# A change to a kernel

A Trainium2 kernel in raw Bass. Each change is traced through the code before it is run; then its result is given, and at the end why.

## The inputs

From the reference program:

~~~python
D_MODEL = 1024
BATCH = 1
SEQ = 256
DEPTH = 2
CHUNK = 64
Q_BLOCK = 128
N_A_LAYERS = DEPTH // 2
N_B_LAYERS = DEPTH - N_A_LAYERS
DIFF_HEAD_DIM = 64
DIFF_V_DIM = 2 * DIFF_HEAD_DIM
DIFF_HEADS = D_MODEL // DIFF_V_DIM
DIFF_WIDTH = DIFF_HEADS * DIFF_V_DIM
MLA_NOPE_DIM = 128
MLA_ROPE_DIM = 64
MLA_V_DIM = 128
MLA_HEADS = D_MODEL // MLA_V_DIM
MLA_Q_RANK = 384
MLA_KV_RANK = 256
ROPE_BASE = 10000.0
N_EXPERTS = 32
N_GROUPS = 8
TOP_K = 2
EXPERT_FF = 256
NORM_EPS = 1e-5
DEEPNORM_ALPHA = (2 * DEPTH) ** 0.25
DEEPNORM_BETA = (8 * DEPTH) ** -0.25
kernel_name = 'hybrid_diffattn_mla_moe_deepnorm'
_drawn_inputs = setup_inputs
def setup_inputs(seed: int = 0) -> dict:
    key = jax.random.key(seed)
    ks = jax.random.split(key, 19)
    d = D_MODEL
    def nrm(k, shape, scale):
        return jax.random.normal(k, shape, dtype=jnp.float32) * scale
    return {
        'x': nrm(ks[0], (BATCH, SEQ, d), 1.0),
        'diff_w_qkv': nrm(ks[1], (N_A_LAYERS, d, 3 * DIFF_WIDTH), d ** -0.5),
        'diff_lambda': nrm(ks[2], (N_A_LAYERS, 4, DIFF_HEAD_DIM), 0.1),
        'diff_subln_g': 1.0 + nrm(ks[3], (N_A_LAYERS, DIFF_V_DIM), 0.01),
        'diff_w_o': nrm(ks[4], (N_A_LAYERS, DIFF_WIDTH, d), DEEPNORM_BETA * DIFF_WIDTH ** -0.5),
        'mla_w_kv_a': nrm(ks[5], (d, MLA_KV_RANK + MLA_ROPE_DIM), d ** -0.5),
        'mla_kv_norm_g': 1.0 + nrm(ks[6], (MLA_KV_RANK,), 0.01),
        'mla_w_kv_b': nrm(ks[7], (MLA_KV_RANK, MLA_HEADS * (MLA_NOPE_DIM + MLA_V_DIM)), MLA_KV_RANK ** -0.5),
        'mla_w_q_a': nrm(ks[8], (N_B_LAYERS, d, MLA_Q_RANK), d ** -0.5),
        'mla_q_norm_g': 1.0 + nrm(ks[9], (N_B_LAYERS, MLA_Q_RANK), 0.01),
        'mla_w_q_b': nrm(ks[10], (N_B_LAYERS, MLA_Q_RANK, MLA_HEADS * (MLA_NOPE_DIM + MLA_ROPE_DIM)), MLA_Q_RANK ** -0.5),
        'mla_w_o': nrm(ks[11], (N_B_LAYERS, MLA_HEADS * MLA_V_DIM, d), DEEPNORM_BETA * (MLA_HEADS * MLA_V_DIM) ** -0.5),
        'router_w': nrm(ks[12], (d, N_EXPERTS), d ** -0.5),
        'router_b': nrm(ks[13], (N_EXPERTS,), 0.01),
        'moe_w_gate': nrm(ks[14], (DEPTH, N_EXPERTS, d, EXPERT_FF), d ** -0.5),
        'moe_w_up': nrm(ks[15], (DEPTH, N_EXPERTS, d, EXPERT_FF), d ** -0.5),
        'moe_w_down': nrm(ks[16], (DEPTH, N_EXPERTS, EXPERT_FF, d), DEEPNORM_BETA * EXPERT_FF ** -0.5),
        'ln_g': 1.0 + nrm(ks[17], (DEPTH, 2, d), 0.01),
        'ln_b': nrm(ks[18], (DEPTH, 2, d), 0.01),
    }
def setup_inputs(seed=0):
    import zlib
    import numpy as np
    out = dict(_drawn_inputs(seed))
    spreads = {}
    factors = {'diff_subln_g': 8.0, 'mla_kv_norm_g': 8.0, 'mla_q_norm_g': 8.0}
    for name, (base, spread) in spreads.items():
        noise = np.random.default_rng([zlib.crc32(name.encode()), seed]).standard_normal(out[name].shape)
        drawn = base * np.exp(spread * noise) if base else spread * noise
        out[name] = jnp.asarray(drawn.astype(out[name].dtype))
    for name, factor in factors.items():
        out[name] = (out[name] * factor).astype(out[name].dtype)
    return out
~~~

## The kernel

This version passes the check below. Parts that the changes do not touch are left out, as marked.

~~~python
import math
from contextlib import ExitStack
import numpy as np
# ... lines 4 to 9 stand in the diff
ACT = mybir.ActivationFunctionType
AX = mybir.AxisListType
P = 128
SEQ = 256
TT = SEQ // P
D = 1024
KD = D // P
# ... lines 17 to 19 left out
HEADS = 8
# ... lines 21 to 24 left out
EXPERTS, GROUPS, FF = 32, 8, 256
# ... lines 26 to 28 left out
PAIRS = EXPERTS // 2
SLOTS = 3
KEY = 1024
NSLOT = 2 * SEQ
BIG = 1e30
GU = KD * FF
DN = (FF // P) * D
SLOT = 4 * GU + 2 * DN
CONST = {}
# ... lines 38 to 42 left out
CONSTS = _at
# ... lines 44 to 75 left out
class Phase:
    def __init__(self, sems, totals, layer):
        self.sems, self.totals, self.layer = sems, totals, layer
    def __getitem__(self, name):
        return self.sems[name]
    def __call__(self, name, n):
        return self.sems[name], n + self.layer * self.totals[name]
def build(nc, consts, x, diff_w_qkv, diff_lambda, diff_subln_g, diff_w_o, mla_w_kv_a, mla_kv_norm_g, mla_w_kv_b,
          mla_w_q_a, mla_q_norm_g, mla_w_q_b, mla_w_o, router_w, router_b, moe_w_gate, moe_w_up, moe_w_down,
          ln_g, ln_b, out):
# ... lines 86 to 97 stand in the diff
        ones_b = sb("ones_b", [P, P], BF16)
        zeros_b = sb("zeros_b", [P, 512], BF16)
        rb = sb("router_b_sb", [P, EXPERTS])
        eps = sb("eps", [P, 1])
# ... lines 102 to 107 stand in the diff
        ln_sd = sb("ln_sd", [P, TT])
        ln_rstd = sb("ln_rstd", [P, TT])
        ln_nb = sb("ln_neg_mean_rstd", [P, TT])
        small = sb("small", [P, 64])
        offs = sb("window_offsets", [P, ROUNDS * EXPERTS + 2], I32)
        ident, ones = (cst[:, slice(*CONST[n])] for n in ("ident", "ones"))
# ... lines 114 to 117 left out
        tri_f = work[:, 8064:8192]
        psum = ctx.enter_context(nc.psum_tensor("psum", [P, 8, 512], F32))
# ... lines 120 to 122 left out
        kT = work[:, 4096:6144].rearrange("p (h t) -> p h t", h=HEADS)
# ... lines 124 to 129 left out
        lam_in = scratch[:, 0:256].rearrange("p (i d) -> p i d", i=4)
# ... lines 131 to 145 left out
        qr_raw = xT[:, 0:4, :].rearrange("p a b -> p (a b)").rearrange("p (t h d) -> p t h d", t=TT, h=HEADS)
        qr_rot = xT[:, 4:8, :].rearrange("p a b -> p (a b)").rearrange("p (t h d) -> p t h d", t=TT, h=HEADS)
        cqT = scratch[:, 0:768].rearrange("p (k t) -> p k t", k=QR // P)
        ckvT = scratch[:, 768:1280].rearrange("p (k t) -> p k t", k=KVR // P)
        krT2 = scratch[:, 1280:1536]
        rope_tmp = scratch[:, 1536:1792].rearrange("p (h d) -> p h d", h=HEADS)
# ... lines 152 to 165 stand in the diff
        diag = scratch[:, 768:1792].rearrange("p (t q n) -> p t q n", t=TT, q=4)
        logit_T = scratch[0:EXPERTS, 0:256]
        iota = scratch[:, 256:768]
# ... lines 169 to 173 left out
        def slot_gu(s, j):
            a = s * SLOT + j * 2 * GU
            return ring[:, a:a + 2 * GU].rearrange("p (u k f) -> p u k f", u=2, k=KD)
        def slot_dn(s, j):
# ... lines 178 to 183 stand in the diff
        ld_wo_a = sem("ld_wo_a")
        ld_kva, ld_qa, ld_qb, ld_kvb, ld_wo_b = (sem(n) for n in ("ld_kva", "ld_qa", "ld_qb", "ld_kvb", "ld_wo_b"))
# ... lines 186 to 192 stand in the diff
        totals = {"sc_ps": 2 * HEADS, "sc_read": 2 * HEADS, "mx_ready": 2 * HEADS, "e_ready": 4 * HEADS,
                  "r_ready": HEADS, "e1_scaled": 2 * HEADS, "p_ready": 2 * HEADS, "pt_ps": HEADS, "pt_sb": HEADS,
                  "o_ps": HEADS, "o_sb": HEADS}
        sems = {n: sem(n) for n in totals}
        at = [Phase(sems, totals, l) for l in range(2)]
# ... lines 198 to 211 stand in the diff
                  "g_ready": PAIRS, "c_ps": PAIRS, "sum_ps": 1}
        sems = {n: sem("moe_" + n) for n in totals}
        mo = [Phase(sems, totals, l) for l in range(2)]
        uses = [len(range(s, PAIRS, SLOTS)) for s in range(SLOTS)]
# ... lines 216 to 234 left out
        def overflows(eng, l):
            eng.wait_ge(*mo[l]("offs_ready", 1))
            n = eng.value_load(offs[0:1, ROUNDS * EXPERTS:ROUNDS * EXPERTS + 1], min_val=0, max_val=SEQ)
            return n > WIN
        def routing():
            c, at_ = {}, 0
# ... lines 241 to 248 left out
        def rotate(eng, link, dst, src, t, tmp, heads):
            shape = [P, heads, 32]
# ... lines 251 to 261 left out
        def _(sp):
            sp.dma_start(cst[:, :], consts[:, 0:CONSTS]).then_inc(ld_cst, 16)
            for t in range(TT):
                sp.dma_start(xs[:, t, :], x[0, t * P:(t + 1) * P, :]).then_inc(ld_x[t], 16)
# ... lines 266 to 288 stand in the diff
            def load_router(l):
                sp.wait_ge(*at[l]("o_ps", HEADS))
# ... lines 291 to 298 stand in the diff
                with sp.If(overflows(sp, l)):
                    sp.wait_ge(*mo[l]("y_ps", PAIRS))
# ... lines 301 to 310 left out
                    sp.wait_ge(ov[l]["y_ps"], PAIRS * (ROUNDS - 1))
            sp.wait_ge(qkv_ps, 12)
            load_pair(0, 0, 0)
            load_pair(0, 1, 1)
            sp.wait_ge(*at[0]("sc_ps", 2 * HEADS))
            load_ln(0)
            load_router(0)
# ... lines 318 to 336 stand in the diff
            load_router(1)
            sp.wait_ge(wo_ps[1], 4)
            load_pair(1, 2, 2)
            moe(1)
            overflow(1)
            sp.wait_ge(*mo[1]("xg_ready", 2 * PAIRS))
            load_ln(3)
            for t in range(TT):
                sp.wait_ge(*ln[3](("x_dve", "x_pool")[t], 1))
                sp.dma_start(out[0, t * P:(t + 1) * P, :], xs[:, t, :]).then_inc(out_done, 16)
            sp.wait_ge(out_done, 16 * TT)
        @block.tensor
        def _(pe):
# ... lines 350 to 362 stand in the diff
                    for c in range(2):
                        for h in range(HEADS):
                            last = mm(psum[:, 2 * t + c, :], oT[:, h, t * P:(t + 1) * P],
                                      w[:, h, c * 512:(c + 1) * 512], h == 0, h == HEADS - 1)
                        last.then_inc(wo_ps[l], 1)
            def diff_attention():
# ... lines 369 to 395 left out
                def scores(h):
                    if h >= 2:
                        pe.wait_ge(*s("sc_read", 2 * (h - 1)))
                    for c in range(2):
                        bank = psum[:, 2 * (h % 2) + c, :]
                        mm(bank[:, 0:P], qz[:, h, c, 0:P], kT[:, h, 0:P], True, True)
                        mm(bank[:, P:3 * P], qz[:, h, c, P:SEQ], kT[:, h, :], True, True).then_inc(s["sc_ps"], 1)
# ... lines 403 to 410 left out
                def values(h):
# ... lines 412 to 418 left out
                    mm(bank[:, P:SEQ], aT[:, 2 * P:3 * P], v[:, 1, hv], False, True).then_inc(s["o_ps"], 1)
# ... lines 420 to 435 left out
            def mla_attention():
# ... lines 437 to 470 left out
                for g in range(12):
# ... lines 472 to 483 left out
                    else:
                        t, half = (g - 8) // 2, (g - 8) % 2
# ... lines 486 to 510 left out
                def scores(h):
# ... lines 512 to 517 left out
                    mm(bank[:, P:3 * P], qrz[:, h, P:SEQ], krT2, False, True).then_inc(s["sc_ps"], 1)
# ... lines 519 to 526 left out
                def values(h):
# ... lines 528 to 533 left out
                    mm(bank[:, P:SEQ], v[:, 1, hv], pT[:, SEQ:3 * P], False, True).then_inc(s["o_ps"], 1)
# ... lines 535 to 540 left out
                    values(h)
                pe.wait_ge(*s("o_sb", HEADS))
# ... lines 543 to 551 stand in the diff
                    last = mm(psum[0:EXPERTS, 0, 0:SEQ], rw[:, k, :], xT[:, k, :], k == 0, k == KD - 1)
                last.then_inc(m["lgt_ps"], 1)
# ... lines 554 to 562 left out
                mm(rank[:, 0:32], tri_b[:, :], chosen[:, 0, :], True, True)
                mm(rank[:, 32:64], tri_b[:, :], chosen[:, 1, :], True, False)
# ... lines 565 to 574 stand in the diff
                pe.wait_ge(*m("sort_dve", 1))
                for t in range(TT):
                    last = mm(psum[:, t, :], ones, diag[:, t, :, :].rearrange("p q n -> p (q n)"), True, True)
                last.then_inc(m["row_ps"], 1)
                pe.wait_ge(*m("sort_act", 4))
# ... lines 580 to 606 left out
                def pair(i, s, first=False):
                    prev = (s + SLOTS - 1) % SLOTS
                    pe.wait_ge(*m("xg_ready", i * 2 + 2))
# ... lines 610 to 612 left out
                    up(s, s).then_inc(m["gu_ps"], 1)
# ... lines 614 to 626 left out
                    down(s).then_inc(m["y_ps"], 1)
# ... lines 628 to 637 left out
                pe.wait_ge(*m("y_act", PAIRS))
                pe.wait_ge(*m("y_dve", PAIRS))
                pe.wait_ge(*m("g_ready", PAIRS))
                combine(s, 0)
                combine(s, 1).then_inc(m["c_ps"], 1)
                with pe.If(overflows(pe, l)):
                    o = ov[l]
                    pe.sem_inc(o["free"], 1)
                    def step(i, r, n):
# ... lines 647 to 652 left out
                        down(0).then_inc(o["y_ps"], 1)
# ... lines 654 to 659 left out
                for b in range(4):
                    last = mm(psum[:, b, :], zeros_b[:, 0:P], zeros_b[:, :], False, True)
# ... lines 662 to 669 stand in the diff
        def _(act):
            chain = Chain(act, act_chain)
# ... lines 672 to 686 stand in the diff
                act.wait_ge(lam_ready, 2)
                act.activation(lam_dot, lam_dot, ACT.Exp).then_inc(lam_exp, 1)
# ... lines 689 to 698 left out
                for g in (8, 10):
                    act.wait_ge(qkv_ps, g + 1)
                    c = (g - 8) // 2
                    act.copy(v[:, 0, c * 512:(c + 1) * 512], psum[:, g % 8, :]).then_inc(qkv_act, 1)
# ... lines 703 to 706 left out
                part = (slice(0, P), slice(P, 3 * P))
# ... lines 708 to 714 left out
                def scale_second(h):
                    act.wait_ge(*s("r_ready", h + 1))
                    for q in range(2):
                        e = lg[:, h % 2, 1, part[q]]
                        act.activation(e, e, ACT.Copy, scale=nlr[:, h % 2, q:q + 1]).then_inc(s["e1_scaled"], 1)
                def out(h):
                    act.wait_ge(*s("o_ps", h + 1))
                    act.copy(o_sb[:, h, :], psum[:, 6 + h % 2, 0:SEQ]).then_inc(s["o_sb"], 1)
# ... lines 723 to 730 left out
                ss, sd = small[:, 32:48], small[:, 48:64]
                act.wait_ge(ss_ready, 1)
                act.activation(sd, ss, ACT.Sqrt, scale=1.0 / P, bias=eps[:, :]).then_inc(sd_ready, 1)
                for b in (0, 2):
                    act.wait_ge(ot_ps, b + 1)
                    act.activation(oT[:, 2 * b:2 * b + 2, :], psum[:, 4 + b, :].rearrange("p (h t) -> p h t", h=2),
                                   ACT.Copy, scale=subg[:, :]).then_inc(ot_sb, 1)
            def mla_attention():
                act_xt(2)
                ss, sd = small[:, 0:4], small[:, 4:8]
                for i, (bank, n) in enumerate(((2, QR), (3, QR), (0, KVR), (1, KVR))):
                    act.wait_ge(mq["a_ps"], i + 1)
                    chain(act.activation(sq_junk[:, 0:n], psum[:, bank, 0:n], ACT.Square, accum_out=ss[:, i:i + 1]))
                    act.activation(sd[:, i:i + 1], ss[:, i:i + 1], ACT.Sqrt, scale=1.0 / n, bias=eps[:, :])\
                       .then_inc(mq["sd"], 1)
                act.wait_ge(mq["ct_ps"], 1)
                act.activation(cqT[:, 0, :], psum[:, 4, 0:SEQ], ACT.Copy, scale=qg[:, 0:1]).then_inc(mq["ct_sb"], 1)
                act.activation(cqT[:, 1, :], psum[:, 4, SEQ:], ACT.Copy, scale=qg[:, 1:2]).then_inc(mq["ct_sb"], 1)
# ... lines 749 to 753 left out
                for g in range(0, 12, 2):
# ... lines 755 to 762 left out
                    else:
                        act.wait_ge(mq["krt_ps"], 1)
                        act.copy(v[:, (g - 8) // 2, 0:512], src).then_inc(mq["b_act"], 1)
                for b in range(2):
                    act.wait_ge(mq["qt_ps"], b + 1)
                    src = psum[0:ROPE, (7, 4)[b], :].rearrange("p (h t) -> p h t", h=2)
                    act.copy(qrz[0:ROPE, 4 * b:4 * b + 4:2, :], src).then_inc(mq["qt_sb"], 1)
# ... lines 770 to 778 left out
                def out(h):
                    act.wait_ge(*s("o_ps", h + 1))
                    act.copy(oT[:, h, :], psum[:, 4 + h % 2, 0:SEQ]).then_inc(s["o_sb"], 1)
                exps(0)
                for h in range(HEADS):
# ... lines 784 to 789 left out
                    act.copy(pT, psum[:, 2 + h % 2, 0:3 * P]).then_inc(s["pt_sb"], 1)
                out(HEADS - 1)
            def moe(l):
                m = mo[l]
# ... lines 794 to 799 stand in the diff
                act.wait_ge(*m("row_ps", 1))
                for t in range(TT):
                    act.copy(gate_row[:, :, t * P:(t + 1) * P],
                             psum[:, t, 2 * P:4 * P].rearrange("p (j n) -> p j n", j=2)).then_inc(m["row_sb_a"], 1)
                def pair(i, s, first=False):
                    act.wait_ge(*m("gu_ps", i + 1))
# ... lines 806 to 809 left out
                    if not first:
                        act.wait_ge(*m("y_ps", i))
                    act.copy(hT, psum[:, 7, 0:FF].rearrange("p (k c) -> p k c", k=2)).then_inc(m["ht_sb"], 1)
                    act.wait_ge(*m("y_ps", i + 1))
                    if not first:
                        act.wait_ge(*m("c_ps", i))
                    act.copy(y_sb[:, 0:512], psum[:, 4, :]).then_inc(m["y_act"], 1)
                pair(0, 0, True)
                for_pairs_1_up(act, pair)
                with act.If(overflows(act, l)):
                    o = ov[l]
                    def step(i, r, n):
                        act.wait_ge(o["gu"], n + 1)
                        act.activation(act_s, psum[:, 6, 0:FF], ACT.Silu).then_inc(o["s"], 1)
                        act.wait_ge(o["ht_ps"], n + 1)
                        act.copy(hT, psum[:, 7, 0:FF].rearrange("p (k c) -> p k c", k=2)).then_inc(o["ht_sb"], 1)
# ... lines 826 to 833 stand in the diff
            layer_norm(2)
            moe(1)
            layer_norm(3)
        @block.vector
        def _(dve):
            chain = Chain(dve, dve_chain)
# ... lines 840 to 863 stand in the diff
            def prepare():
                dve.memset(zeros_b[:, :], 0.0).then_inc(cast_ready, 1)
                dve.memset(eps[:, :], EPS).then_inc(lam_ready, 1)
                dve.wait_ge(ld_cst, 16)
# ... lines 868 to 874 stand in the diff
                dve.tensor_reduce(lam_dot, lam_prod, AX.X, ALU.add).then_inc(lam_ready, 1)
                dve.wait_ge(lam_exp, 1)
                chain(dve.tensor_tensor(nlam[:, :], lam_dot[:, 1:2], lam_dot[:, 0:1], ALU.subtract))
                chain(dve.tensor_scalar(nlam[:, :], nlam[:, :], LAMBDA_INIT, None, ALU.subtract))
                chain(dve.tensor_scalar(subg[:, :], subg[:, :], 1.0 - LAMBDA_INIT, None, ALU.mult))
                for g in (1, 3):
                    dve.wait_ge(qkv_ps, g + 1)
                    for c in range(2):
                        rows = slice(c * DH, (c + 1) * DH)
                        dve.tensor_scalar(qz[rows, 2 * g:2 * g + 2, c, :],
                                          psum[rows, g, :].rearrange("p (h t) -> p h t", h=2), DH ** -0.5, None,
                                          ALU.mult).then_inc(qkv_dve, 1)
# ... lines 887 to 918 left out
                def probabilities(h):
                    dve.wait_ge(*s("e1_scaled", 2 * (h + 1)))
                    for q, part in enumerate((slice(0, P), slice(P, 3 * P))):
                        dve.scalar_tensor_tensor(out=lg[:, h % 2, 0, part], in0=lg[:, h % 2, 0, part],
                                                 scalar=rec[:, h % 2, q, 0:1], in1=lg[:, h % 2, 1, part],
                                                 op0=ALU.mult, op1=ALU.add).then_inc(s["p_ready"], 1)
# ... lines 925 to 938 left out
                ss, sd = small[:, 32:48], small[:, 48:64]
# ... lines 940 to 946 left out
                dve.reciprocal(small[:, 32:48], sd).then_inc(rs_ready, 1)
                dve.wait_ge(rs_ready, 1)
                o4 = o_sb[:, 0:4, :].rearrange("p h (q d) -> p h q d", q=2)
                dve.tensor_tensor(o4, o4, rs[:, 0:4, :].unsqueeze(3).broadcast_to([P, 4, 2, P]), ALU.mult)\
                   .then_inc(on_dve, 1)
                for b in (1, 3):
                    dve.wait_ge(ot_ps, b + 1)
                    dve.tensor_scalar(oT[:, 2 * b:2 * b + 2, :], psum[:, 4 + b, :].rearrange("p (h t) -> p h t", h=2),
# ... lines 955 to 960 stand in the diff
                    chain(dve.reciprocal(rstd[:, i:i + 1], sd[:, i:i + 1]))
                    dst = c_q[:, i, :] if i < 2 else c_kv[:, i - 2, :]
                    dve.tensor_scalar(dst, psum[:, bank, 0:n], rstd[:, i:i + 1], None, ALU.mult)\
# ... lines 964 to 967 left out
                dve.tensor_scalar(cqT[:, 2, :], psum[:, 5, 0:SEQ], qg[:, 2:3], None, ALU.mult).then_inc(mq["ct_sb"], 1)
# ... lines 969 to 977 left out
                for g in range(1, 12, 2):
# ... lines 979 to 984 left out
                    if g < 4:
                        dve.tensor_scalar(qnT[:, 2 * g:2 * g + 2, :], src.rearrange("p (h t) -> p h t", h=2), MLA_SCALE,
                                          None, ALU.mult).then_inc(mq["b_dve"], 1)
# ... lines 988 to 995 left out
                dve.tensor_copy(krT2, psum[:, 6, 0:SEQ]).then_inc(mq["krt_sb"], 1)
# ... lines 997 to 1014 left out
                def probabilities(h):
                    dve.wait_ge(*s("e_ready", 2 * (h + 1)))
                    chain(dve.reciprocal(rec[:, h % 2, :], sums[:, h % 2, :]))
                    for q, part in enumerate((slice(0, P), slice(P, 3 * P))):
                        dve.tensor_scalar(mlg[:, h % 2, part], mlg[:, h % 2, part], rec[:, h % 2, q:q + 1], None,
                                          ALU.mult).then_inc(s["p_ready"], 1)
# ... lines 1021 to 1023 left out
                    if h + 1 < HEADS:
                        logits(h + 1)
                    probabilities(h)
# ... lines 1027 to 1032 stand in the diff
                both = TT * EXPERTS
                def tt(dst, a, b, op):
                    chain(dve.tensor_tensor(dst, a, b, op))
# ... lines 1036 to 1067 left out
                    chain(dve.tensor_reduce(c["k1"], te(c["e1"]), AX.X, ALU.max))
# ... lines 1069 to 1072 left out
                dve.tensor_tensor(c["chosen"], oh[:, 0], oh[:, 1], ALU.add).then_inc(m["m_ready"], 1)
                kg = small[:, 0:8].rearrange("p (q t) -> p q t", q=4)
                slot = small[:, 8:12].rearrange("p (j t) -> p j t", j=2)
                total = small[:, 12:14]
                prod = c["prod"].rearrange("p (j n) -> p j n", j=2)
# ... lines 1078 to 1080 left out
                    chain(dve.tensor_reduce(dst, c["prod"].rearrange("p (j t e) -> p j t e", j=2, t=TT), AX.X, ALU.add))
# ... lines 1082 to 1101 left out
                tt(te(c["start"]), te(rank), per_tile(start, EXPERTS), ALU.add)
                pick(slot, c["start"])
                tt(te(c["rank"]), te(rank), per_tile(ekey, EXPERTS), ALU.add)
                tt(prod, oh2, c["rank"].unsqueeze(1).broadcast_to([P, 2, both]), ALU.mult)
                dve.tensor_reduce(kg[:, 0:2, :], c["prod"].rearrange("p (j t e) -> p j t e", j=2, t=TT), AX.X, ALU.add)\
# ... lines 1107 to 1115 stand in the diff
                    dve.tensor_copy(xsT[:, k, 0:NSLOT], psum[:, k, :]).then_inc(m["sort_dve"], 1)
                dve.wait_ge(*m("row_ps", 1))
                dve.wait_ge(*m("row_sb_a", TT))
                for t in range(TT):
                    dve.tensor_scalar(key_row[:, :, t * P:(t + 1) * P],
                                      psum[:, t, 0:2 * P].rearrange("p (j n) -> p j n", j=2), rowc, None,
                                      ALU.subtract).then_inc(m["row_sb_d"], 1)
                dve.wait_ge(*m("row_sb_d", TT))
                def weights(i, r, buf, part, ready, n):
                    at_ = ecol[:, bass.ds(i + r * PAIRS, 1)]
                    dve.scalar_tensor_tensor(out=comb[:, buf, :], in0=key_row[:, 0, :], scalar=at_,
                                             in1=gate_row[:, 0, :], op0=ALU.is_equal, op1=ALU.mult).then_inc(part, 1)
                    dve.scalar_tensor_tensor(out=g_tmp, in0=key_row[:, 1, :], scalar=at_,
                                             in1=gate_row[:, 1, :], op0=ALU.is_equal, op1=ALU.mult).then_inc(part, 1)
                    dve.wait_ge(part, n * 2 + 2)
                    dve.tensor_tensor(comb[:, buf, :], comb[:, buf, :], g_tmp, ALU.add).then_inc(ready, 1)
                def pair(i, s, first=False):
# ... lines 1133 to 1135 left out
                    dve.tensor_tensor(h_sb, psum[:, 6, FF:2 * FF], act_s, ALU.mult).then_inc(m["h_ready"], 1)
# ... lines 1137 to 1139 left out
                    dve.wait_ge(*m("y_ps", i + 1))
# ... lines 1141 to 1145 left out
                with dve.If(overflows(dve, l)):
                    o = ov[l]
                    dve.wait_ge(*m("c_ps", PAIRS))
                    def step(i, r, n):
                        dve.wait_ge(o["free"], n + 1)
                        dve.wait_ge(o["s"], n + 1)
                        dve.tensor_tensor(h_sb, psum[:, 6, FF:2 * FF], act_s, ALU.mult).then_inc(o["h"], 1)
                        weights(i, r, 0, o["g_part"], o["g"], n)
                        dve.wait_ge(o["y_ps"], n + 1)
# ... lines 1155 to 1160 left out
            layer_norm(1, lambda t: dve.wait_ge(*mo[0]("sum_ps", 1)))
            mla_attention()
# ... lines 1163 to 1173 stand in the diff
            def windows(i, r, buf, ready):
                for j in range(2):
                    a = pool.value_load(offs[0:1, bass.ds(r * EXPERTS + i * 2 + j, 1)], min_val=0, max_val=NSLOT)
                    last = pool.tensor_copy(xg[:, buf, :, j * WIN:(j + 1) * WIN], xsT[:, :, bass.ds(a, WIN)])
                    last.then_inc(ready, 1)
            def moe(l):
                m = mo[l]
                pool.wait_ge(*ln[2 * l]("x_dve", 1))
# ... lines 1182 to 1187 stand in the diff
                    for q in range(4):
                        pool.tensor_scalar(diag[:, t, q, :], ident, kg[:, q, t:t + 1], None, ALU.mult)\
                            .then_inc(m["diag_ready"], 1)
                pool.wait_ge(*m("offs_ready", 1))
                pool.wait_ge(*m("sort_act", 4))
                pool.wait_ge(*m("sort_dve", 4))
                pool.wait_ge(*m("pad_zero", 1))
                def pair(i, s):
                    pool.wait_ge(*m("gu_ps", i - 2))
# ... lines 1197 to 1201 left out
                with pool.If(overflows(pool, l)):
                    pool.wait_ge(*m("gu_ps", PAIRS))
# ... lines 1204 to 1207 left out
                    pool.wait_ge(ov[l]["xg"], 2 * PAIRS * (ROUNDS - 1))
# ... lines 1209 to 1211 left out
            pool.tensor_tensor(o_sq[:, 4:8, :], o_sb[:, 4:8, :], o_sb[:, 4:8, :], ALU.mult).then_inc(sq_ready, 1)
# ... lines 1213 to 1219 left out
            pool.wait_ge(*mo[0]("xg_ready", 2 * PAIRS))
# ... lines 1221 to 1247 left out
~~~

## The check

Each version is built for the chip and then run in the instruction-level simulator with its race detector on. The run must end, and the outputs must be finite and agree with the reference within bounds. A version can fail by a data race, a semaphore race, a deadlock, NaN or inf, wrong values, a read of memory that it has not written, or a refusal by the build. The simulator fills memory that was never written with NaN and refuses most reads of bytes that still belong to an earlier tile. The race detector takes semaphore waits and drains, with what follows from them, as order. Queue order serves between TensorE's matmuls and transposes, except in the row-tile case below; on another engine it does not order a compute instruction's write after an earlier compute instruction's read, whatever the distance. It also counts as data races, when nothing orders them, two engines on one PSUM bank and 32-partition quadrant, reads included; two matmuls from different row tiles of one tiling mode into one bank and quadrant; and two Pool instructions in which different Q7 cores both read or both write the same 16 partitions, the cores being counted from each operand's start partition. A wait on an engine's compute instruction covers its earlier compute instructions. Most reads of SBUF or PSUM bytes last written under another tensor's name are refused, padding included.

## Change 1, to the kernel above

~~~diff
--- before.py
+++ after.py
@@ -4,6 +4,7 @@
 import concourse.bass as bass
 from concourse import mybir
 F32 = mybir.dt.float32
+F32R = mybir.dt.float32r
 BF16 = mybir.dt.bfloat16
 I32 = mybir.dt.int32
 ALU = mybir.AluOpType
@@ -86,12 +87,16 @@
     with ExitStack() as ctx:
         def sb(name, shape, dt=F32):
             return ctx.enter_context(nc.sbuf_tensor(name, shape, dt))
+        def sb_and_rounded(name, shape):
+            t = sb(name, shape)
+            size = 4 * int(np.prod(shape[1:]))
+            return t, nc.alloc_sbuf_tensor_at(name + "_rounded", shape, F32R, offset=nc.sbuf_base - size)
         def sem(name):
             return ctx.enter_context(nc.semaphore(name))
         ring = sb("ring", [P, SLOTS * SLOT])
         xs = sb("x_res", [P, TT, D])
-        xT = sb("x_T", [P, KD, SEQ])
-        work = sb("work", [P, 8192])
+        xT, xT_r = sb_and_rounded("x_T", [P, KD, SEQ])
+        work, work_r = sb_and_rounded("work", [P, 8192])
         scratch = sb("scratch", [P, 1920])
         cst = sb("cst", [P, CONSTS])
         tri_b = sb("tri_b", [P, P], BF16)
@@ -102,6 +107,8 @@
         subg = sb("subln_g_sb", [P, 1])
         qg = sb("q_norm_g_sb", [P, QR // P])
         kvg = sb("kv_norm_g_sb", [P, KVR // P])
+        gcol = sb("ln_g_cols", [P, 3, KD])
+        bcol = sb("ln_b_cols", [P, 3, KD])
         nlam = sb("neg_lambda", [P, 1])
         ln_stats = sb("ln_stats", [P, TT, 2, 6])
         ln_mv = sb("ln_mean_var", [P, TT, 2])
@@ -152,14 +159,25 @@
         rope_tmp2 = sq_junk[:, 0:256].rearrange("p (h d) -> p h d", h=HEADS)
         mlg = scratch[:, 0:768].rearrange("p (b n) -> p b n", b=2)
         pT = scratch[:, 768:1152]
-        gb = [(kT if n % 2 == 0 else work[:, 0:2048].rearrange("p (h t) -> p h t", h=HEADS))
-              .rearrange("p h t -> p (h t)").rearrange("p (s n) -> p s n", s=2) for n in range(4)]
+        gb = [a.rearrange("p (s n) -> p s n", s=2) for a in (
+            work[:, 4096:6144], ring[:, SLOT + 10240:2 * SLOT], work[:, 4096:6144], work[:, 0:2048])]
         XW = NSLOT + WIN
         xsT = work[:, 0:KD * XW].rearrange("p (k s) -> p k s", k=KD)
         xg = work[:, KD * XW:KD * XW + SLOTS * KD * P].rearrange("p (b k c) -> p b k c", b=SLOTS, k=KD)
         top = work[:, KD * XW + 2 * KD * P:KD * XW + 3 * KD * P]
         rw = work[:, 7680:7936].rearrange("p (k e) -> p k e", k=KD)
+        hi_parts = [xT_r[:, 4:8, :].rearrange("p a b -> p (a b)").rearrange("p (k n) -> p k n", k=KD),
+                    work_r[:, 7680:8192].rearrange("p (k n) -> p k n", k=4),
+                    work_r[:, 7 * XW:7 * XW + NSLOT].rearrange("p (k n) -> p k n", k=4)]
+        hi_of = [(0, 0, KD), (1, 0, 4), (1, 4, KD)]
+        xs_lo = work_r[:, KD * XW:KD * XW + TT * D].rearrange("p (t k n) -> p t k n", t=TT, k=KD)
+        def xs_tiles(t, k0, k1):
+            return xs[:, t, :].rearrange("p (n k) -> p k n", k=KD)[:, k0:k1, :]
+        def xs_hi(t, k):
+            part, first = (0, 0) if t == 0 else (1 + k // 4, 4 * (k // 4))
+            return hi_parts[part][:, k - first, :]
         onehot = xT[:, 0:4, :].rearrange("p a b -> p (a b)").rearrange("p (t s) -> p t s", t=TT)
+        onehot_r = xT_r[:, 0:4, :].rearrange("p a b -> p (a b)").rearrange("p (t s) -> p t s", t=TT)
         y_sb = xT[:, 0:4, :].rearrange("p a b -> p (a b)")
         key_row = xT[:, 4:6, :]
         gate_row = xT[:, 6:8, :]
@@ -178,6 +196,7 @@
             a = s * SLOT + 4 * GU + j * DN
             return ring[:, a:a + DN].rearrange("p (k n) -> p k n", k=FF // P)
         ld_x = [sem(f"ld_x{t}") for t in range(TT)]
+        MISC = 7
         ld_cst, ld_misc, ld_lam = sem("ld_cst"), sem("ld_misc"), sem("ld_lam")
         ld_rw = [sem(f"ld_router{l}") for l in range(2)]
         ld_qkv = [sem(f"ld_qkv{c}") for c in range(6)]
@@ -186,7 +205,7 @@
         sems = {"gb": sem("ld_ln")}
         ld_gb = [Phase(sems, {"gb": 32}, n) for n in range(4)]
         cast_ready, zeroed, lam_ready, lam_exp = (sem(n) for n in ("cast_ready", "zeroed", "lam_ready", "lam_exp"))
-        totals = {"ps": 4, "sb": 4}
+        totals = {"ps": 4, "sb": KD}
         sems = {n: sem("xt_" + n) for n in totals}
         xt = [Phase(sems, totals, n) for n in range(4)]
         qkv_ps, qkv_act, qkv_dve = sem("qkv_ps"), sem("qkv_act"), sem("qkv_dve")
@@ -198,14 +217,14 @@
         sq_ready, ss_ready, sd_ready, rs_ready = sem("sq_ready"), sem("ss_ready"), sem("sd_ready"), sem("rs_ready")
         on_dve, on_pool, ot_ps, ot_sb = sem("on_dve"), sem("on_pool"), sem("ot_ps"), sem("ot_sb")
         wo_ps = [sem(f"wo_ps{l}") for l in range(2)]
-        totals = {"var": TT, "sd": TT, "rstd": TT, "norm": TT, "x_dve": 1, "x_pool": 1}
+        totals = {"var": TT, "sd": TT, "rstd": TT, "norm": TT + 1, "x_dve": 1, "x_pool": 1}
         sems = {n: sem("ln_" + n) for n in totals}
         ln = [Phase(sems, totals, n) for n in range(4)]
         mq = {n: sem("mla_" + n) for n in (
             "a_ps", "sq", "sd", "rstd", "c_ready", "kr_raw", "kr_rot", "ct_ps", "ct_sb", "qr_ps", "qr_raw", "qr_rot_dve",
             "qr_rot_pool", "b_ps", "b_sb", "b_act", "b_dve", "qt_ps", "qt_sb", "krt_ps", "krt_sb", "zeroed")}
         totals = {"lgt_ps": 1, "lgt_sb": 1, "lg_ps": 1, "score": 1, "m_ready": 1, "rank_ps": 1, "offs_ready": 1,
-                  "iota_ready": 1, "hot_ready": TT, "pad_zero": 1, "key_ready": 1, "sort_ps": KD, "sort_act": KD // 2,
+                  "iota_ready": 1, "hi_ready": 3, "lo_ready": 3, "hot_ready": TT, "pad_zero": 1, "key_ready": 1, "sort_ps": KD, "sort_act": KD // 2,
                   "sort_dve": KD // 2, "diag_ready": 4 * TT, "row_ps": 1, "row_sb_a": TT, "row_sb_d": TT,
                   "xg_ready": 2 * PAIRS, "gu_ps": PAIRS, "s_ready": PAIRS, "h_ready": PAIRS, "ht_ps": PAIRS,
                   "ht_sb": PAIRS, "y_ps": PAIRS, "y_act": PAIRS, "y_dve": PAIRS, "g_part": 2 * PAIRS,
@@ -266,23 +285,19 @@
             wq = diff_w_qkv[0].rearrange("(p k) n -> p k n", k=KD)
             for c in range(6):
                 sp.dma_start(wqkv[:, c, :, :], wq[:, :, c * 512:(c + 1) * 512]).then_inc(ld_qkv[c], 16)
-                if c == 0:
-                    sp.dma_start(tri_f, consts[:, CONSTS:CONSTS + P]).then_inc(ld_misc, 16)
-                    sp.dma_start(lam_in, diff_lambda[0].partition_broadcast(P)).then_inc(ld_lam, 16)
             sp.dma_start(wo_a, diff_w_o[0].rearrange("(h p) n -> p h n", p=P)).then_inc(ld_wo_a, 16)
-            sp.dma_start(rb[:, :], router_b.partition_broadcast(P)).then_inc(ld_misc, 16)
-            with nc.allow_non_contiguous_dma(reason="norm scales as columns, once"):
-                sp.dma_start(subg[:, :], diff_subln_g[0].rearrange("(p a) -> p a", a=1)).then_inc(ld_misc, 16)
-                sp.dma_start(qg[:, :], mla_q_norm_g[0].rearrange("(k p) -> p k", p=P)).then_inc(ld_misc, 16)
-                sp.dma_start(kvg[:, :], mla_kv_norm_g.rearrange("(k p) -> p k", p=P)).then_inc(ld_misc, 16)
-            def load_pair(l, i, s):
+            def load_gate_up(l, i, s):
                 for j in range(2):
                     for u, w in enumerate((moe_w_gate, moe_w_up)):
                         sp.dma_start(slot_gu(s, j)[:, u, :, :],
                                      w[l, i * 2 + j].rearrange("(p k) f -> p k f", k=KD)).then_inc(rings[l][s]["gu"], 16)
+            def load_down(l, i, s):
                 for j in range(2):
                     sp.dma_start(slot_dn(s, j), moe_w_down[l, i * 2 + j].rearrange("(k p) n -> p k n", p=P))\
                       .then_inc(rings[l][s]["dn"], 16)
+            def load_pair(l, i, s):
+                load_gate_up(l, i, s)
+                load_down(l, i, s)
             def load_ln(n):
                 sp.dma_start(gb[n][:, 0, :], ln_g[n // 2, n % 2].partition_broadcast(P)).then_inc(ld_gb[n]["gb"], 16)
                 sp.dma_start(gb[n][:, 1, :], ln_b[n // 2, n % 2].partition_broadcast(P)).then_inc(ld_gb[n]["gb"], 16)
@@ -291,8 +306,10 @@
                 sp.dma_start(rw, router_w.rearrange("(p k) n -> p k n", k=KD)).then_inc(ld_rw[l], 16)
             def moe(l):
                 def reload(i, s):
+                    sp.wait_ge(*mo[l]("gu_ps", i - 2))
+                    load_gate_up(l, i, s)
                     sp.wait_ge(*mo[l]("y_ps", i - 2))
-                    load_pair(l, i, s)
+                    load_down(l, i, s)
                 reload(3, 0)
                 for_pairs_4_up(sp, reload)
             def overflow(l):
@@ -318,19 +335,21 @@
             sp.wait_ge(wo_ps[0], 4)
             load_pair(0, 2, 2)
             moe(0)
-            sp.wait_ge(*mo[0]("y_ps", 14))
+            sp.wait_ge(*mo[0]("gu_ps", 14))
             sp.dma_start(qa, mla_w_q_a[0].rearrange("(p k) n -> p k n", k=KD)).then_inc(ld_qa, 16)
             sp.dma_start(kva, mla_w_kv_a.rearrange("(p k) n -> p k n", k=KD)).then_inc(ld_kva, 16)
+            sp.wait_ge(*mo[0]("y_ps", 14))
+            load_ln(1)
             sp.dma_start(qb, mla_w_q_b[0].rearrange("(k p) n -> p k n", p=P)).then_inc(ld_qb, 16)
             sp.wait_ge(*mo[0]("y_ps", 15))
             sp.dma_start(kvb, mla_w_kv_b.rearrange("(k p) n -> p k n", p=P)).then_inc(ld_kvb, 16)
             sp.dma_start(wo_b, mla_w_o[0].rearrange("(h p) n -> p h n", p=P)).then_inc(ld_wo_b, 16)
             overflow(0)
-            sp.wait_ge(*mo[0]("xg_ready", 2 * PAIRS))
-            load_ln(1)
             sp.wait_ge(*mo[0]("y_ps", PAIRS))
             load_pair(1, 0, 0)
             sp.wait_ge(mq["b_ps"], 4)
+            sp.wait_ge(*ln[1]("x_dve", 1))
+            sp.wait_ge(*ln[1]("x_pool", 1))
             load_pair(1, 1, 1)
             sp.wait_ge(*at[1]("sc_ps", HEADS))
             load_ln(2)
@@ -350,13 +369,15 @@
             def mm(dst, lhsT, rhs, start, stop):
                 return pe.matmul(dst, lhsT, rhs, start=start, stop=stop, skip_group_check=True)
             def transpose_x(n):
-                for b in range(4):
-                    for k in (2 * b, 2 * b + 1):
-                        for t in range(TT):
-                            at_ = (k % 2) * SEQ + t * P
-                            last = pe.transpose(psum[:, 4 + b, at_:at_ + P], xs[:, t, k::KD], ident)
-                    last.then_inc(xt[n]["ps"], 1)
-                pe.wait_ge(*xt[n]("sb", 4))
+                for t in range(TT):
+                    if n:
+                        pe.wait_ge(*ln[n - 1]("norm", (1, 3)[t]))
+                    for k in range(KD):
+                        at_ = (k % 2) * SEQ + t * P
+                        last = pe.transpose(psum[:, 4 + k // 2, at_:at_ + P], xs[:, t, k::KD], ident)
+                        if t and k % 2:
+                            last.then_inc(xt[n]["ps"], 1)
+                pe.wait_ge(*xt[n]("sb", KD))
             def out_projection(l, w, ld):
                 pe.wait_ge(ld, 16)
                 for t in range(TT):
@@ -543,9 +564,6 @@
                 out_projection(1, wo_b, ld_wo_b)
             def moe(l):
                 m = mo[l]
-                n = 2 * l
-                pe.wait_ge(*ln[n]("x_dve", 1))
-                pe.wait_ge(*ln[n]("x_pool", 1))
                 transpose_x(2 * l + 1)
                 pe.wait_ge(ld_rw[l], 16)
                 for k in range(KD):
@@ -565,10 +583,14 @@
                 mm(rank[:, 32:64], ones_b[:, :], chosen[:, 0, :], False, True)
                 mm(rank[:, 64:96], ones_b[:, :], chosen[:, 0, :], True, False)
                 mm(rank[:, 64:96], ones_b[:, :], chosen[:, 1, :], False, True).then_inc(m["rank_ps"], 1)
+                pe.wait_ge(*m("hi_ready", 3))
+                pe.wait_ge(*m("lo_ready", 3))
                 pe.wait_ge(*m("hot_ready", TT))
                 for k in range(KD):
                     for t in range(TT):
-                        last = mm(psum[:, k, :], xs[:, t, k::KD], onehot[:, t, :], t == 0, t == TT - 1)
+                        for half, part in enumerate((xs_hi(t, k), xs_lo[:, t, k, :])):
+                            last = mm(psum[:, k, :], part, onehot_r[:, t, :],
+                                      t == 0 and half == 0, t == TT - 1 and half == 1)
                     last.then_inc(m["sort_ps"], 1)
                 pe.wait_ge(*m("diag_ready", 8))
                 pe.wait_ge(*m("sort_act", 1))
@@ -662,8 +684,6 @@
                 last.then_inc(m["sum_ps"], 1)
             diff_attention()
             moe(0)
-            pe.wait_ge(*ln[1]("x_dve", 1))
-            pe.wait_ge(*ln[1]("x_pool", 1))
             mla_attention()
             moe(1)
         @block.scalar
@@ -672,15 +692,21 @@
             def act_xt(n):
                 for b in (0, 2):
                     act.wait_ge(*xt[n]("ps", b + 1))
-                    act.copy(xT[:, 2 * b:2 * b + 2, :], psum[:, 4 + b, :].rearrange("p (k t) -> p k t", k=2))\
-                       .then_inc(xt[n]["sb"], 1)
+                    if n == 0:
+                        act.copy(xT[:, 2 * b:2 * b + 2, :], psum[:, 4 + b, :].rearrange("p (k t) -> p k t", k=2))\
+                           .then_inc(xt[n]["sb"], 2)
+                        continue
+                    for k in (2 * b, 2 * b + 1):
+                        act.activation(xT[:, k, :], psum[:, 4 + b, (k % 2) * SEQ:(k % 2 + 1) * SEQ], ACT.Identity,
+                                       scale=gcol[:, n - 1, k:k + 1], bias=bcol[:, n - 1, k:k + 1])\
+                           .then_inc(xt[n]["sb"], 1)
             def layer_norm(n):
                 for t in range(TT):
                     act.wait_ge(*ln[n]("var", t + 1))
                     act.activation(ln_sd[:, t:t + 1], ln_mv[:, t, 1:2], ACT.Sqrt, bias=eps[:, :]).then_inc(ln[n]["sd"], 1)
-                for t in range(TT):
+                    cols = (slice(0, D), slice(0, D // 2))[t]
                     act.wait_ge(*ln[n]("rstd", t + 1))
-                    act.activation(xs[:, t, :], xs[:, t, :], ACT.Identity, scale=ln_rstd[:, t:t + 1],
+                    act.activation(xs[:, t, cols], xs[:, t, cols], ACT.Identity, scale=ln_rstd[:, t:t + 1],
                                    bias=ln_nb[:, t:t + 1]).then_inc(ln[n]["norm"], 1)
             def diff_attention():
                 act_xt(0)
@@ -794,6 +820,9 @@
                 act_xt(2 * l + 1)
                 act.wait_ge(*m("lg_ps", 1))
                 act.activation(routing()["score"], psum[:, 1, 0:64], ACT.Sigmoid).then_inc(m["score"], 1)
+                for part, (t, k0, k1) in zip(hi_parts, hi_of):
+                    act.wait_ge(*ln[2 * l](("x_dve", "x_pool")[t], 1))
+                    act.copy(part, xs_tiles(t, k0, k1)).then_inc(m["hi_ready"], 1)
                 for k in range(0, KD, 2):
                     act.wait_ge(*m("sort_ps", k + 1))
                     act.copy(xsT[:, k, 0:NSLOT], psum[:, k, :]).then_inc(m["sort_act"], 1)
@@ -826,8 +855,19 @@
                         act.wait_ge(o["y_ps"], n + 1)
                         act.copy(y_sb[:, 0:512], psum[:, 4, :]).then_inc(o["y_act"], 1)
                     overflow_steps(act, step)
+            act.dma_start(tri_f, consts[:, CONSTS:CONSTS + P]).then_inc(ld_misc, 16)
+            act.dma_start(lam_in, diff_lambda[0].partition_broadcast(P)).then_inc(ld_lam, 16)
+            act.dma_start(rb[:, :], router_b.partition_broadcast(P)).then_inc(ld_misc, 16)
+            with nc.allow_non_contiguous_dma(reason="norm scales as columns, once"):
+                act.dma_start(subg[:, :], diff_subln_g[0].rearrange("(p a) -> p a", a=1)).then_inc(ld_misc, 16)
+                act.dma_start(qg[:, :], mla_q_norm_g[0].rearrange("(k p) -> p k", p=P)).then_inc(ld_misc, 16)
+                act.dma_start(kvg[:, :], mla_kv_norm_g.rearrange("(k p) -> p k", p=P)).then_inc(ld_misc, 16)
+                for col, w in ((gcol, ln_g), (bcol, ln_b)):
+                    act.dma_start(col[:, :, :], w.rearrange("l j (p k) -> p (l j) k", k=KD)[:, 0:3, :])\
+                       .then_inc(ld_misc, 16)
             diff_attention()
             layer_norm(0)
+            act.wait_ge(ld_misc, 16 * MISC)
             moe(0)
             layer_norm(1)
             mla_attention()
@@ -840,24 +880,41 @@
             def dve_xt(n):
                 for b in (1, 3):
                     dve.wait_ge(*xt[n]("ps", b + 1))
-                    dve.tensor_copy(xT[:, 2 * b:2 * b + 2, :], psum[:, 4 + b, :].rearrange("p (k t) -> p k t", k=2))\
-                       .then_inc(xt[n]["sb"], 1)
+                    if n == 0:
+                        dve.tensor_copy(xT[:, 2 * b:2 * b + 2, :], psum[:, 4 + b, :].rearrange("p (k t) -> p k t", k=2))\
+                           .then_inc(xt[n]["sb"], 2)
+                        continue
+                    for k in (2 * b, 2 * b + 1):
+                        dve.tensor_scalar(xT[:, k, :], psum[:, 4 + b, (k % 2) * SEQ:(k % 2 + 1) * SEQ],
+                                          gcol[:, n - 1, k:k + 1], bcol[:, n - 1, k:k + 1], ALU.mult, ALU.add)\
+                           .then_inc(xt[n]["sb"], 1)
             def layer_norm(n, ready):
-                for t in range(TT):
+                def add(t):
                     ready(t)
                     chain(dve.scalar_tensor_tensor(out=xs[:, t, :], in0=xs[:, t, :], scalar=ALPHA,
                                                    in1=psum[:, 2 * t:2 * t + 2, :].rearrange("p b n -> p (b n)"),
                                                    op0=ALU.mult, op1=ALU.add))
+                def statistics(t):
                     for c in range(2):
                         chain(dve.bn_stats(ln_stats[:, t, c, :], xs[:, t, c * 512:(c + 1) * 512]))
                     dve.bn_aggr(ln_mv[:, t, :], ln_stats[:, t, :, :].rearrange("p c s -> p (c s)"))\
                        .then_inc(ln[n]["var"], 1)
-                for t in range(TT):
+                def scales(t):
                     dve.wait_ge(*ln[n]("sd", t + 1))
                     chain(dve.reciprocal(ln_rstd[:, t:t + 1], ln_sd[:, t:t + 1]))
                     dve.tensor_scalar(ln_nb[:, t:t + 1], ln_mv[:, t, 0:1], ln_rstd[:, t:t + 1], -1.0, ALU.mult,
                                       ALU.mult).then_inc(ln[n]["rstd"], 1)
-                dve.wait_ge(*ln[n]("norm", 1))
+                add(0)
+                statistics(0)
+                add(1)
+                scales(0)
+                statistics(1)
+                scales(1)
+                dve.wait_ge(*ln[n]("rstd", 2))
+                dve.tensor_scalar(xs[:, 1, D // 2:], xs[:, 1, D // 2:], ln_rstd[:, 1:2], ln_nb[:, 1:2], ALU.mult,
+                                  ALU.add).then_inc(ln[n]["norm"], 1)
+            def scale_shift(n):
+                dve.wait_ge(*ln[n]("norm", 3))
                 dve.wait_ge(*ld_gb[n]("gb", 32))
                 chain(dve.tensor_tensor(xs[:, 0, :], xs[:, 0, :], gb[n][:, 0, :], ALU.mult))
                 dve.tensor_tensor(xs[:, 0, :], xs[:, 0, :], gb[n][:, 1, :], ALU.add).then_inc(ln[n]["x_dve"], 1)
@@ -868,7 +925,7 @@
                 dve.tensor_copy(ones_b[:, :], ones).then_inc(cast_ready, 1)
             def diff_attention():
                 dve_xt(0)
-                dve.wait_ge(ld_misc, 80)
+                dve.wait_ge(ld_misc, 16 * MISC)
                 dve.tensor_copy(tri_b[:, :], tri_f).then_inc(cast_ready, 1)
                 dve.wait_ge(ld_lam, 16)
                 chain(dve.tensor_tensor(lam_prod, lam_in[:, 0::2, :], lam_in[:, 1::2, :], ALU.mult))
@@ -955,6 +1012,8 @@
                                       subg[:, :], None, ALU.mult).then_inc(ot_sb, 1)
             def mla_attention():
                 dve_xt(2)
+                dve.wait_ge(*xt[2]("ps", 4))
+                scale_shift(1)
                 sd, rstd = small[:, 4:8], small[:, 8:12]
                 for i, (bank, n) in enumerate(((2, QR), (3, QR), (0, KVR), (1, KVR))):
                     dve.wait_ge(mq["sd"], i + 1)
@@ -1027,6 +1086,8 @@
             def moe(l):
                 m = mo[l]
                 dve_xt(2 * l + 1)
+                dve.wait_ge(*xt[2 * l + 1]("ps", 4))
+                scale_shift(2 * l)
                 dve.wait_ge(*m("lgt_ps", 1))
                 dve.tensor_copy(logit_T, psum[0:EXPERTS, 0, 0:SEQ]).then_inc(m["lgt_sb"], 1)
                 c = routing()
@@ -1107,9 +1168,9 @@
                    .then_inc(m["key_ready"], 1)
                 dve.wait_ge(*m("iota_ready", 1))
                 for t in range(TT):
-                    chain(dve.tensor_scalar(onehot[:, t, :], iota, slot[:, 0, t:t + 1], None, ALU.is_equal))
-                    dve.scalar_tensor_tensor(out=onehot[:, t, :], in0=iota, scalar=slot[:, 1, t:t + 1],
-                                             in1=onehot[:, t, :], op0=ALU.is_equal, op1=ALU.add)\
+                    chain(dve.tensor_scalar(onehot_r[:, t, :], iota, slot[:, 0, t:t + 1], None, ALU.is_equal))
+                    dve.scalar_tensor_tensor(out=onehot_r[:, t, :], in0=iota, scalar=slot[:, 1, t:t + 1],
+                                             in1=onehot_r[:, t, :], op0=ALU.is_equal, op1=ALU.add)\
                        .then_inc(m["hot_ready"], 1)
                 for k in range(1, KD, 2):
                     dve.wait_ge(*m("sort_ps", k + 1))
@@ -1163,11 +1224,14 @@
             layer_norm(2, lambda t: dve.wait_ge(wo_ps[1], 2 * t + 2))
             moe(1)
             layer_norm(3, lambda t: dve.wait_ge(*mo[1]("sum_ps", 1)))
+            scale_shift(3)
         @block.gpsimd
         def _(pool):
             chain = Chain(pool, pool_chain)
             def layer_norm(n):
-                pool.wait_ge(*ln[n]("norm", 2))
+                pool.wait_ge(*ln[n]("norm", 3))
+                if n < 3:
+                    pool.wait_ge(*xt[n + 1]("ps", 4))
                 pool.wait_ge(*ld_gb[n]("gb", 32))
                 chain(pool.tensor_tensor(xs[:, 1, :], xs[:, 1, :], gb[n][:, 0, :], ALU.mult))
                 pool.tensor_tensor(xs[:, 1, :], xs[:, 1, :], gb[n][:, 1, :], ALU.add).then_inc(ln[n]["x_pool"], 1)
@@ -1182,6 +1246,11 @@
                 pool.iota(iota, pattern=[[1, NSLOT]], base=0, channel_multiplier=0,
                           allow_small_or_imprecise_dtypes=True).then_inc(m["iota_ready"], 1)
                 pool.memset(xsT[:, :, NSLOT:], 0.0).then_inc(m["pad_zero"], 1)
+                pool.wait_ge(*ln[2 * l]("x_pool", 1))
+                for n, (part, (t, k0, k1)) in enumerate(zip(hi_parts, hi_of)):
+                    pool.wait_ge(*m("hi_ready", n + 1))
+                    pool.tensor_tensor(xs_lo[:, t, k0:k1, :], xs_tiles(t, k0, k1), part, ALU.subtract)\
+                        .then_inc(m["lo_ready"], 1)
                 pool.wait_ge(*m("key_ready", 1))
                 kg = small[:, 0:8].rearrange("p (q t) -> p q t", q=4)
                 for t in range(TT):
~~~

### Trace

1. The diff, in order.
- F32R, `sb_and_rounded`: float32r aliases of `x_T` and `work`.
- `gcol`, `bcol`: [P,3,8], 192 bytes per partition together.
- `gb[1]` moves to the ring; `hi_parts`, `xs_lo`, `onehot_r` lie over xT and work.
- `xt["sb"]` counts 8, `norm` counts 3, `hi_ready` and `lo_ready` are new.
- Small loads move to ACT, `MISC = 7`. Gate/up reloads wait `gu_ps`, down reloads `y_ps`.
- PE transposes the normalized rows before scale and shift; the evacuation applies them.
- Layer norm is interleaved and one half row goes to DVE; sorting uses hi and lo float32r matmuls.

2. Layout. `xg` has 128 columns as two windows, so WIN is 64, XW is 576 and KD*XW is 4608. `xs_lo` is work 4608:6656, just below `top` at 6656. `hi_parts[1]` is 7680:8192, `hi_parts[2]` is 4032:4544, `hi_parts[0]` is xT 4:8. The pad memset for k=7 touches 4544:4608, for k=6 it touches 3968:4032. No two of these live areas overlap.

3. Does the alias break the name rule? hi is written by `act.copy(part, ...)`, lo by Pool through `work_r`, the one-hot by DVE through `onehot_r`; PE and Pool read under those same names. Afterwards `key_row`, `gate_row`, `y_sb` and `xsT` are written under the old names before their reads. The sizes, 8192 and 32768 bytes, need no padding, so `nc.sbuf_base - size` is the start of the tensor if the base stands at its end. That builder detail is not printed.

4. Is the reuse ordered? hi part 0 covers xT read by the router matmul: ACT has passed `lg_ps`, which PE raises after that matmul. Part 1 covers `rw`, with the same wait. Part 2 covers `gb[0]`/`gb[2]` from 4096: ACT waits `x_pool` for t=1 and has already waited `x_dve` for part 0, so both users of the scales are done. Pool writes `xs_lo` over gb's columns from 4608 on after its own `x_pool` and after `hi_ready`, which carries `x_dve`. `xsT[:, 7]` overwrites hi part 2 only after `sort_ps` 8, when every sort matmul is done. xg overwrites xs_lo after `sort_act` 4 and `sort_dve` 4. Closed.

5. Indices. `xs_tiles` gives column n*8+k, the same as the old `xs[:, t, k::KD]`. `xs_hi(1, 5)` is part 2, local index 1; `hi_of[2]` starts at 4. Bank k takes four matmuls: start at t=0 hi, stop at t=1 lo. Both operands are float32r, written by engines as that dtype. hi plus lo restores the value closely.

6. Can `norm` 1 be met by the wrong increment? ACT raises it after t=0 and after t=1's first half; DVE raises it for the second half. DVE's op follows `scales(1)`, which waits `sd` 2. ACT issues that Sqrt after its t=0 activation, and a wait on an engine's compute instruction covers its earlier compute instructions. So the first increment is always ACT's t=0. `norm` 3 needs all. Phases step by TT+1=3. No ambiguity.

7. Layer norm by hand: add(0), statistics(0), add(1), scales(0), statistics(1), scales(1). ACT waits var 1, rstd 1, var 2, rstd 2: no cycle. DVE waits its own `rstd` 2 before using `ln_nb`; the halves 0:512 and 512:1024 are disjoint.

8. Transposes. At t=0 PE writes banks 4 to 7 after `norm` 1, which follows DVE's `scales(0)` and so its reads of banks 2 and 3 in add(1); the banks are disjoint as well. Signals come only at t=1 with k odd, four in all, when that bank is complete. `sb`: n=0 gives 4 times 2, otherwise 8 times 1; the PE wait is 8. An increment of 2 departs from the habit in the Trainium skill's overview page that compute semaphores go by 1; whether the builder objects is not shown, and `then_inc` takes a number.

9. In-place scaling of xs: DVE and Pool both wait `xt["ps"]` 4, so PE's reads are over. Layer norm 3 has no transpose; `scale_shift(3)` and Pool's n=3 path skip that wait properly.

10. PE loses its waits on `x_dve` and `x_pool`. For ln 0 and 2, ACT's and Pool's hi/lo chain restores the order toward the next layer norm. For ln 1, does DVE's layer_norm(2) read xs[:, 1] before Pool's scaling? Pool's later `qr_rot_pool` work stands in MLA, and PE needs it before the scores; if layer_norm(1) precedes it on Pool, a wait on it covers the scaling. The placement lies in lines left out at 1213 to 1247.

11. `gb[1]`: SLOT is 12288, so SLOT+10240 to 2*SLOT is slot 1's second down matrix. Pair 13 uses slot 1; `y_ps` 14 precedes `load_ln(1)`. qa, kva and qb need 3072+2560+4608=10240 columns, exactly the rest. qa and kva now load at `gu_ps` 14, safe if they lie in the first 8192 columns; their declarations are left out. `load_pair(1, 1, 1)` waits both `x_dve` and `x_pool` of ln 1. kvb and wo_b still follow `y_ps` 15.

12. Reload: i=3 waits `gu_ps` 1, then `y_ps` 1; i=15 waits 13 and 13. PE has met the earlier gu count before raising `gu_ps`, so two uses never mix on the `gu` semaphore. SP cannot block PE: both waits concern pairs already loaded.

13. `ld_misc`: tri, rb, subg, qg, kvg, gcol, bcol make seven; ACT and DVE wait 112. gcol takes feature p*8+k, matching partition p of tile k; rows (l j) 0 to 2 match n-1. The early ACT DMAs write `tri_f` and `lam_in`, which nothing printed writes earlier. PSUM reads with [P,1] scale and bias are legal on both engines.

14. `ld_gb` phases: load 1 follows `y_ps` 14, after ln 0's waits; load 2 follows the MLA scores and ln 1's signals. Ordered.

15. Forecast: no fault follows from the printed lines. The riskiest new access is ACT and Pool writing hi and lo over the scales in work 4096:6144; `x_dve` and `x_pool` ahead of `hi_ready` close it. Residual doubt lies in the alias allocation, the slot 1 layout and Pool's order in MLA.

Verdict before the run: it passes the check (chance of passing: 77 in 100).

### Result

The version passed the check.

## Why change 1 passed

A near version read memory that it had not written, or went out of bounds:

~~~text
RuntimeError: Attempt to read data for sbuf tensor x_T (id: 8) accessed memory that's potentially conflicting with
  - x_T_rounded_49 (line 93, 
~~~

From that version to this one:

~~~diff
--- before.py
+++ after.py
@@ -1171,5 +1171,5 @@
                     chain(dve.tensor_scalar(onehot_r[:, t, :], iota, slot[:, 0, t:t + 1], None, ALU.is_equal))
                     dve.scalar_tensor_tensor(out=onehot_r[:, t, :], in0=iota, scalar=slot[:, 1, t:t + 1],
-                                             in1=onehot[:, t, :], op0=ALU.is_equal, op1=ALU.add)\
+                                             in1=onehot_r[:, t, :], op0=ALU.is_equal, op1=ALU.add)\
                        .then_inc(m["hot_ready"], 1)
                 for k in range(1, KD, 2):
~~~

The change gives the same SBUF bytes two names: `sb_and_rounded` lays a float32r tensor over `x_T` and another over `work`. By the check's stated rule, most reads of bytes last written under another tensor's name are refused, so a read should use the name of the last writer.

The easiest place to break this is the one-hot, which is built in two passes. The first `tensor_scalar` writes `onehot_r[:, t, :]`, and the following `scalar_tensor_tensor` reads that partial result back on the same engine. The passing line has `in1=onehot_r[:, t, :]`, so writer and reader share one name, and `chain` stands around the first pass.

The near version differs only there, with `in1=onehot[:, t, :]`. Its message reports a read of `x_T` conflicting with `x_T_rounded_49`. The part shown prints no instruction, but this operand is all that differs and the other version passes, so this is the read that was refused. The address and values wanted were the same; only the name was wrong.

The other new areas keep the rule: `hi_parts` and `xs_lo` are written through the rounded views, and PE's matmuls and Pool's subtraction take the same views. `key_row`, `gate_row`, `y_sb` and `xsT` are then written under the plain names before they are read. Whether a chip would mind the near version's name is not run.

The trace in hindsight. The forecast was right. Step 3 decided it: it asked whether the alias breaks the name rule. It named the one-hot's DVE writer and the readers on PE and Pool, but passed over DVE's own second-pass read, `in1=onehot_r[:, t, :]`, which is where the near version failed. The closing step ranked the hi and lo writes as riskiest instead.

Step 3 left the builder's offset open, step 8 the increment of 2, step 10 Pool's place in MLA, and step 11 the first 8192 columns; steps 10 and 11 rest on left-out lines. The pass settles these for the build and the simulator, not for a chip.

To carry over. When a change lays a second tensor name over the same SBUF bytes, check for each read, including the in-place operand of a two-pass build on one engine, that it uses the name under which those bytes were last written.
